# A change to a kernel

A Trainium2 kernel in Tile. Each change is traced through the code before it is run; then its result is given, and at the end why.

## The inputs

From the reference program:

~~~python
D_MODEL = 1024
BATCH = 1
SEQ = 256
DEPTH = 2
CHUNK = 64
HEAD_DIM = 64
ROT_DIM = HEAD_DIM // 4
ROPE_THETA = 500000.0
N_HEADS_A = 6
N_HEADS_B = 5
N_HEADS_C = 5
WIDTH_A = N_HEADS_A * HEAD_DIM
WIDTH_B = N_HEADS_B * HEAD_DIM
WIDTH_C = N_HEADS_C * HEAD_DIM
MIX_WIDTH = WIDTH_A + WIDTH_B + WIDTH_C
IDX_HEADS = 8
IDX_DIM = 64
TOPK_MAX = 256
PREV_CHUNKS = 8
BAND = (PREV_CHUNKS + 1) * CHUNK
REL_CLIP = 128
Q_BLOCK = 128
N_BRANCH = 3
FFN_HIDDEN = -(-8 * D_MODEL // (3 * 256)) * 256
RMS_EPS = 1e-6
FORGET_BIAS_LO = 2.0
FORGET_BIAS_HI = 6.0
SPLIT_SIZES = (WIDTH_A, WIDTH_A, WIDTH_A, IDX_HEADS * IDX_DIM, IDX_DIM, IDX_HEADS,
               3 * WIDTH_B, 3 * WIDTH_C, N_HEADS_C, N_BRANCH * D_MODEL)
IN_WIDTH = sum(SPLIT_SIZES)
kernel_name = 'hybrid_gated_streaming_encoder'
_drawn_inputs = setup_inputs
def setup_inputs(seed: int = 0) -> dict:
    key = jax.random.key(seed)
    ks = jax.random.split(key, 16)
    f32 = jnp.float32
    D = D_MODEL
    nrm = jax.random.normal
    x = nrm(ks[0], (BATCH, SEQ, D), f32)
    c = nrm(ks[1], (BATCH, D), f32)
    offset = jax.random.randint(ks[2], (BATCH, 1), 0, 4096, dtype=jnp.int32)
    positions = offset + jnp.arange(SEQ, dtype=jnp.int32)[None, :]
    ada_w = 0.5 * D ** -0.5 * nrm(ks[3], (DEPTH, D, 6 * D), f32)
    ada_b = 0.01 * nrm(ks[4], (DEPTH, 6 * D), f32)
    norm1_g = 1.0 + 0.05 * nrm(ks[5], (DEPTH, D), f32)
    w_in = D ** -0.5 * nrm(ks[6], (DEPTH, D, IN_WIDTH), f32)
    f_off = sum(SPLIT_SIZES[:8])
    forget_b = jax.random.uniform(ks[7], (DEPTH, N_HEADS_C), f32, FORGET_BIAS_LO, FORGET_BIAS_HI)
    b_in = (0.01 * nrm(ks[8], (DEPTH, IN_WIDTH), f32)).at[:, f_off:f_off + N_HEADS_C].add(forget_b)
    rel_bias = 0.5 * nrm(ks[9], (DEPTH, N_HEADS_B, 2 * REL_CLIP + 1), f32)
    w_branch = WIDTH_B ** -0.5 * nrm(ks[10], (DEPTH, MIX_WIDTH, D), f32)
    w_out = D ** -0.5 * nrm(ks[11], (DEPTH, D, D), f32)
    norm2_g = 1.0 + 0.05 * nrm(ks[12], (DEPTH, D), f32)
    w_ffn_in = D ** -0.5 * nrm(ks[13], (DEPTH, D, 2 * FFN_HIDDEN), f32)
    w_ffn_out = FFN_HIDDEN ** -0.5 * nrm(ks[14], (DEPTH, FFN_HIDDEN, D), f32)
    final_g = 1.0 + 0.05 * nrm(ks[15], (D,), f32)
    return {'x': x, 'c': c, 'positions': positions, 'ada_w': ada_w, 'ada_b': ada_b,
            'norm1_g': norm1_g, 'w_in': w_in, 'b_in': b_in, 'rel_bias': rel_bias,
            'w_branch': w_branch, 'w_out': w_out, 'norm2_g': norm2_g,
            'w_ffn_in': w_ffn_in, 'w_ffn_out': w_ffn_out, 'final_g': final_g}
def setup_inputs(seed=0):
    import zlib
    import numpy as np
    out = dict(_drawn_inputs(seed))
    spreads = {}
    factors = {'ada_b': 3.546, 'norm1_g': 3.352, 'rel_bias': 2.782}
    for name, (base, spread) in spreads.items():
        noise = np.random.default_rng([zlib.crc32(name.encode()), seed]).standard_normal(out[name].shape)
        drawn = base * np.exp(spread * noise) if base else spread * noise
        out[name] = __import__('jax').numpy.asarray(drawn.astype(out[name].dtype))
    for name, factor in factors.items():
        out[name] = (out[name] * factor).astype(out[name].dtype)
    return out
~~~

## The kernel

This version passes the check below. Parts that the changes do not touch are left out, as marked.

~~~python
import math
from contextlib import ExitStack
import numpy as np
import concourse.bass as bass
import concourse.tile as tile
from concourse import mybir
from concourse._compat import with_exitstack
from concourse.masks import make_identity
F32 = mybir.dt.float32
F32R = mybir.dt.float32r
I32 = mybir.dt.int32
AF = mybir.ActivationFunctionType
OP = mybir.AluOpType
PSUM = bass.MemoryType.PSUM
P = 128
D = 1024
S = 256
T = 2
DEPTH = 2
KT = D // P
HD = 64
FFN = 2816
FKT = FFN // P
W_A, W_BC = 384, 320
H_A, H_BC = 6, 5
IN_WIDTH = 6733
EPS = 1e-6
TOPK = 64
ROT, HALF = 16, 8
MASKED = -1e30
NOT_ADMITTED = -3.0e38
TAKEN = -3.3e38
O_QA, O_KA, O_VA, O_QI, O_KI = 0, 384, 768, 1152, 1664
O_B, O_C, O_F, O_G = 1736, 2696, 3656, 3661
IN_BLOCKS = [
# ... lines 36 to 39 left out
FFN_BLOCKS = [(o, min(512, FFN - o)) for o in range(0, FFN, 512)]
FFN_OUT_UNITS = [(k0, 4, cb) for k0 in range(0, FKT - 6, 4) for cb in range(2)] + [
    (k0, n, cb) for cb in range(2) for k0, n in ((FKT - 6, 4), (FKT - 2, 2))]
ADA_ORDER = ["sc1", "sh1", "g1", "sc2", "sh2", "g2"]
ADA_COL = {"sh1": 0, "sc1": 1, "g1": 2, "sh2": 3, "sc2": 4, "g2": 5}
BRANCH_ROWS = [(0, W_A), (W_A, W_BC), (W_A + W_BC, W_BC)]
def _in_offsets():
    off, out = 0, []
    for _, _, w in IN_BLOCKS:
        out.append(off)
        off += D * w
    return out, off
IN_OFF, IN_SIZE = _in_offsets()
@with_exitstack
def hybrid_encoder(ctx: ExitStack, tc: tile.TileContext, a):
    nc = tc.nc
    RAW_BUFS, SPLIT_BUFS = 3, 6
    const = ctx.enter_context(tc.tile_pool(name="const", bufs=1))
    mods = ctx.enter_context(tc.tile_pool(name="mods", bufs=2))
    rows = ctx.enter_context(tc.tile_pool(name="rows", bufs=1))
    rawp = ctx.enter_context(tc.tile_pool(name="rawp", bufs=RAW_BUFS))
    splitp = ctx.enter_context(tc.tile_pool(name="splitp", bufs=SPLIT_BUFS))
    work = ctx.enter_context(tc.tile_pool(name="work", bufs=2))
    small = ctx.enter_context(tc.tile_pool(name="small", bufs=4))
    psum = ctx.enter_context(tc.tile_pool(name="psum", bufs=1, space=PSUM))
    ctx.enter_context(tc.manual_schedule())
    def ps_gemm(w):
        return psum.tile([P, 512], F32, tag="g", name="ps_g", bufs=4)[:, :w]
    def ps_x():
        return psum.tile([P, 512], F32, tag="x", name="ps_x", bufs=4)
    def flat(src, off, dims):
        return bass.AP(tensor=src.tensor, offset=src.offset + off, ap=dims)
    plan = []
    st_load, st_item, st_piece = [0], [0], [0]
    raws, ready = {}, []
    pieces_out, pieces_done = [0], [0]
    def emit_load(i):
        it = plan[i]
        if it[0] == "w":
            _, src, off, nk, w = it
        else:
            _, l, name, cb, kg = it
            src, nk, w = a["ada_w"], 4, 512
            off = ((l * 6 + ADA_ORDER.index(name)) * 2 + cb) * 2 * P * 2048 + kg * P * 2048
        raw = rawp.tile([P, 4 * 512], F32, tag="raw", name="raw")
        nc.sync.dma_start(raw[:, :nk * w], flat(src, off, [[nk * w, P], [1, nk * w]]))
        raws[i] = raw
    def pump(limit=99):
        while st_load[0] < len(plan) and st_load[0] < st_item[0] + RAW_BUFS:
            emit_load(st_load[0])
            st_load[0] += 1
        while limit > 0 and st_item[0] < len(plan) and pieces_out[0] - pieces_done[0] < SPLIT_BUFS:
            i = st_item[0]
            it = plan[i]
            limit -= 1
            if it[0] == "w":
                _, src, off, nk, w = it
                k = st_piece[0]
                n = min(2, nk - k)
                hi = splitp.tile([P, 2 * 512], F32R, tag="whi", name="whi")[:, :n * w]
                lo = splitp.tile([P, 2 * 512], F32R, tag="wlo", name="wlo")[:, :n * w]
                r = raws[i][:, k * w:(k + n) * w]
                nc.scalar.activation(hi, r, AF.Copy)
                nc.vector.tensor_sub(lo, r, hi.bitcast(F32))
                ready.append((hi.rearrange("p (k w) -> p k w", w=w), lo.rearrange("p (k w) -> p k w", w=w), n))
                pieces_out[0] += 1
                st_piece[0] = k + n
                if st_piece[0] < nk:
                    continue
                st_piece[0] = 0
            else:
                ada_mac(*it[1:], raws[i])
            del raws[i]
            st_item[0] += 1
            while st_load[0] < len(plan) and st_load[0] < st_item[0] + RAW_BUFS:
                emit_load(st_load[0])
                st_load[0] += 1
    def get():
        while not ready:
            pump(1)
        return ready.pop(0)
    def done(n=1):
        pieces_done[0] += n
        pump()
    WINDOW = 2
    queue, active = [], []
    def tick():
        while len(active) < WINDOW and queue and not (queue[0] is None and active):
            g = queue.pop(0)
            if g is not None:
                active.append(g)
        for g in list(active):
            try:
                next(g)
            except StopIteration:
                active.remove(g)
    urgent = []
    def beat():
        for g in list(urgent):
            try:
                next(g)
            except StopIteration:
                urgent.remove(g)
        tick()
    def drain(flag=None):
        while (queue or active or urgent) if flag is None else not flag():
            beat()
    cond = const.tile([P, KT], F32, name="cond")
    nc.gpsimd.dma_start(cond, a["cT"])
    x_sb = []
    for t in range(T):
        xt = const.tile([P, D], F32, name=f"x{t}")
        nc.gpsimd.dma_start(xt, a["x"][t * P:(t + 1) * P, :])
        x_sb.append(xt)
    adab = const.tile([P, DEPTH, 6, KT], F32, name="adab")
    nc.gpsimd.dma_start(adab, a["ada_bT"])
    ngain = const.tile([P, DEPTH, 2, KT], F32, name="ngain")
    nc.gpsimd.dma_start(ngain, a["norm_gT"])
    posi = const.tile([P, T], I32, name="posi")
    nc.gpsimd.dma_start(posi, a["posT"])
    nc.scalar.activation(cond, cond, AF.Silu)
    ident = const.tile([P, P], F32, name="ident")
    make_identity(nc, ident)
    ones = const.tile([P, P], F32, name="ones")
    nc.vector.memset(ones, 1.0)
    neghalf = const.tile([P, 1], F32, name="neghalf")
    nc.vector.memset(neghalf, -0.5)
    tri = const.tile([P, P], F32, name="tri")
    causal = const.tile([P, 384], F32, name="causal")
    halfpi = const.tile([P, 1], F32, name="halfpi")
    cc = const.tile([P, T, ROT], F32, name="cc")
    sn = const.tile([P, T, HALF], F32, name="sn")
    nsn = const.tile([P, T, HALF], F32, name="nsn")
    def more_constants():
        nc.vector.memset(halfpi, math.pi / 2)
        nc.gpsimd.affine_select(out=tri, in_=ones, compare_op=OP.is_ge, fill=0.0, base=0,
                                pattern=[[1, P]], channel_multiplier=-1)
        nc.vector.memset(causal, 0.0)
        for o in (0, 256):
            nc.gpsimd.affine_select(out=causal[:, o:o + P], in_=causal[:, o:o + P], compare_op=OP.is_ge,
                                    fill=-MASKED, base=0, pattern=[[-1, P]], channel_multiplier=1)
    def rope_tables():
        inv = small.tile([P, HALF], F32, name="inv", bufs=1)
# ... lines 183 to 185 left out
        posf = small.tile([P, T], F32, name="posf", bufs=1)
        nc.vector.tensor_copy(posf, posi)
        r = small.tile([P, T, HALF], F32, name="ang", bufs=1)
# ... lines 189 to 191 left out
        k = small.tile([P, T, HALF], F32, name="kk", bufs=1)
        kh = small.tile([P, T, HALF], F32, name="kh", bufs=1)
# ... lines 194 to 199 left out
        for i in range(4):
            part = rest if i == 3 else math.floor(rest / 2.0 ** e) * 2.0 ** e
            rest -= part
            e -= 12
# ... lines 204 to 210 left out
        nc.vector.tensor_scalar(nsn, sn, -1.0, None, op0=OP.mult)
    def mm3(ps, lh, ll, wh, wl, start, stop):
        nc.tensor.matmul(ps, lh, wh, start=start, stop=False)
        nc.tensor.matmul(ps, lh, wl, start=False, stop=False)
        nc.tensor.matmul(ps, ll, wh, start=False, stop=stop)
    hT = [const.tile([P, T, KT, P], F32R, name=f"hT{i}") for i in range(2)]
    def evac_split(ps, hi, lo):
        nc.scalar.activation(hi, ps, AF.Copy)
        nc.vector.tensor_sub(lo, ps, hi.bitcast(F32))
    def part(i, t, g):
        return hT[i][:, t, g * 4:g * 4 + 4, :].rearrange("p k q -> p (k q)")
    mod, acc = {}, {}
    def ada_mac(l, name, cb, kg, r):
        if kg == 0:
            acc[0] = work.tile([P, 512], F32, tag="acc", name="acc")
        ac = acc[0]
        for k in range(4):
            s = cond[:, kg * 4 + k:kg * 4 + k + 1]
            wk = r[:, k * 512:(k + 1) * 512]
            if kg == 0 and k == 0:
                nc.vector.tensor_scalar(ac, wk, s, None, op0=OP.mult)
            else:
                nc.vector.scalar_tensor_tensor(ac, wk, s, ac, op0=OP.mult, op1=OP.add)
        if kg == 1:
            urgent.append(ada_sum(l, name, cb, ac))
    def ada_sum(l, name, cb, ac):
        yield
        if cb == 0:
            mod[l, name] = mods.tile([P, KT], F32, tag="m" + name, name="m" + name)
        m = mod[l, name][:, cb * 4:cb * 4 + 4]
        ps = ps_x()
        for j in range(4):
            nc.tensor.matmul(ps[:, j:j + 1], ac[:, j * P:(j + 1) * P], ones[:, 0:1], start=True, stop=True)
        nc.vector.tensor_add(m, ps[:, :4], adab[:, l, ADA_COL[name], cb * 4:cb * 4 + 4])
        if name[:2] == "sc":
            which = int(name[2]) - 1
            nc.vector.scalar_tensor_tensor(m, m, 1.0, ngain[:, l, which, cb * 4:cb * 4 + 4],
                                           op0=OP.add, op1=OP.mult)
        if name[0] != "g":
            return
        yield
        if cb == 0:
            mod[l, name + "row"] = rows.tile([P, D], F32, tag="grow", name="grow")
        ps = ps_x()
        for j in range(4):
            nc.tensor.transpose(ps[:, j * P:(j + 1) * P], m[:, j:j + 1].to_broadcast([P, P]), ident)
        nc.scalar.copy(mod[l, name + "row"][:, cb * 512:(cb + 1) * 512], ps)
    class Norm:
        def __init__(self, t, l=None, which=None):
            self.t, self.l, self.which = t, l, which
            self.sq = small.tile([P, 2], F32, name="sq")
            self.xn = work.tile([P, D], F32, tag="xn", name="xn")
        def square(self, cb):
            cs = slice(cb * 512, (cb + 1) * 512)
            nc.scalar.activation(self.xn[:, cs], x_sb[self.t][:, cs], AF.Square, accum_out=self.sq[:, cb:cb + 1])
        def rstd(self):
            v = small.tile([P, 1], F32, name="var")
            nc.gpsimd.tensor_tensor(v, self.sq[:, 0:1], self.sq[:, 1:2], op=OP.add)
            nc.gpsimd.tensor_scalar(v, v, 1.0 / D, EPS, op0=OP.mult, op1=OP.add)
            self.rs = small.tile([P, 1], F32, name="rs")
            nc.gpsimd.tensor_tensor(self.rs, v, neghalf, op=OP.pow)
        def scale(self):
            nc.vector.tensor_scalar(self.xn, x_sb[self.t], self.rs, None, op0=OP.mult)
        def transpose(self, g):
            ps = ps_x()
            for j in range(4):
                kt = g * 4 + j
                nc.tensor.transpose(ps[:, j * P:(j + 1) * P], self.xn[:, kt * P:(kt + 1) * P], ident)
            return ps
        def modulate(self, g, ps):
            sc, sh = mod[self.l, f"sc{self.which}"], mod[self.l, f"sh{self.which}"]
            h = work.tile([P, 512], F32, tag="h32", name="h32")
            for j in range(4):
                kt = g * 4 + j
                js = slice(j * P, (j + 1) * P)
                if j % 2:
                    nc.scalar.activation(h[:, js], ps[:, js], AF.Identity, bias=sh[:, kt:kt + 1],
                                         scale=sc[:, kt:kt + 1])
                else:
                    nc.vector.tensor_scalar(h[:, js], ps[:, js], sc[:, kt:kt + 1], sh[:, kt:kt + 1],
                                            op0=OP.mult, op1=OP.add)
# ... lines 292 to 294 left out
    def piece_mm(ps, t, kt0, pc, last, act=hT, beats=True):
        wh, wl, n = pc
        for k in range(n):
            kt = kt0 + k
            for tt in ((0, 1) if t is None else (t,)):
                mm3(ps[tt], act[0][:, tt, kt, :], act[1][:, tt, kt, :], wh[:, k], wl[:, k],
                    start=(kt == 0), stop=(kt == last))
            if beats:
                beat()
    def block(w):
        ps = [ps_gemm(w) for _ in range(T)]
        for p in range(4):
            piece_mm(ps, None, 2 * p, get(), KT - 1)
            done()
        return ps
    def residual(l, name, t, cb, ps):
        g = mod[l, name + "row"][:, cb * 512:(cb + 1) * 512]
        xs = x_sb[t][:, cb * 512:(cb + 1) * 512]
        tmp = work.tile([P, 512], F32, tag="tmp", name="tmp")
        nc.vector.tensor_mul(tmp, ps, g)
        nc.vector.tensor_add(xs, xs, tmp)
    def closing(l, name, pso, pcs, k0, last, act, norms, first_w):
        n = sum(pc[2] for pc in pcs[0])
        def run(t, cb, mid=None):
            kt = k0
            for i, pc in enumerate(pcs[cb]):
                piece_mm({t: pso[t, cb]}, t, kt, pc, last, act)
                kt += pc[2]
                if mid is not None and i == 0:
                    mid()
        run(0, 0)
        residual(l, name, 0, 0, pso[0, 0])
        norms[0].square(0)
        run(0, 1)
        residual(l, name, 0, 1, pso[0, 1])
        norms[0].square(1)
        norms[0].rstd()
        norms[0].scale()
        run(1, 0)
        done(len(pcs[0]))
        residual(l, name, 1, 0, pso[1, 0])
        norms[1].square(0)
        if first_w is None:
            norms[0].finish()
            run(1, 1)
            done(len(pcs[1]))
            residual(l, name, 1, 1, pso[1, 1])
            norms[1].square(1)
            norms[1].rstd()
            norms[1].finish()
            return None
        def mid():
            for g in range(2):
                norms[0].modulate(g, norms[0].transpose(g))
        run(1, 1, mid)
        done(len(pcs[1]))
        residual(l, name, 1, 1, pso[1, 1])
        norms[1].square(1)
        norms[1].rstd()
        norms[1].scale()
        ps = [ps_gemm(first_w) for _ in range(T)]
        held = []
        for p in range(4):
            held.append(get())
            piece_mm(ps, 0, 2 * p, held[p], KT - 1, beats=False)
            if p == 2:
                for g in range(2):
                    norms[1].modulate(g, norms[1].transpose(g))
        for p in range(4):
            piece_mm(ps, 1, 2 * p, held[p], KT - 1)
            done()
        return ps
    def mixer(l, ap, first):
        st = {}
        y = [work.tile([P, D], F32, tag="xn", name=f"y{t}") for t in range(T)]
        def bias_row(c0, w):
            b = work.tile([P, 512], F32, tag="brow", name="bias")[:, :w]
            nc.gpsimd.dma_start(b, flat(a["b_in"], l * IN_WIDTH + c0, [[0, P], [1, w]]))
            return b
        def rope(view, t):
            H = view.shape[1]
            xr = view[:, :, 0:ROT]
            ta = ap.tile([P, 8, ROT], F32, tag="ra", name="ra")[:, :H]
            tb = ap.tile([P, 8, ROT], F32, tag="rb", name="rb")[:, :H]
            def bc(v):
                return v[:, None, :].to_broadcast([P, H, v.shape[1]])
            nc.gpsimd.tensor_tensor(ta, xr, bc(cc[:, t]), op=OP.mult)
            nc.gpsimd.tensor_tensor(tb[:, :, :HALF], xr[:, :, HALF:], bc(nsn[:, t]), op=OP.mult)
            nc.gpsimd.tensor_tensor(tb[:, :, HALF:], xr[:, :, :HALF], bc(sn[:, t]), op=OP.mult)
            nc.gpsimd.tensor_tensor(xr, ta, tb, op=OP.add)
        def to_pairs(src, width, dst, scale):
            n = -(-width // P)
            for p0 in range(0, n, 2):
                m = min(2, n - p0)
                ps = ps_x()
                for j in range(m):
                    c = (p0 + j) * P
                    w = min(P, width - c)
                    for t in range(T):
                        nc.tensor.transpose(ps[:w, j * S + t * P:j * S + (t + 1) * P], src[t][:, c:c + w], ident)
                full = [j for j in range(m) if (p0 + j + 1) * P <= width]
                if full:
                    f = len(full)
                    nc.scalar.activation(dst[:, p0:p0 + f, :].rearrange("p a b -> p (a b)"), ps[:, :f * S],
                                         AF.Copy, scale=scale)
                if len(full) < m:
                    w = width - (p0 + m - 1) * P
                    nc.scalar.activation(dst[:w, p0 + m - 1, :], ps[:w, (m - 1) * S:m * S], AF.Copy, scale=scale)
                yield
        def biased(ps, w, b):
            out = []
            for t in range(T):
                pr = ap.tile([P, 512], F32, tag="pr", name="pr", bufs=4)
                nc.vector.tensor_add(pr[:, :w], ps[t], b)
                out.append(pr)
            return out
        def heads(v, H):
            return v.rearrange("p (h d) -> p h d", d=HD)
        def evac(name, w, ps, b):
            if name == "qi":
                pr = biased(ps, w, b)
                for t in range(T):
                    rope(heads(pr[t][:, :512], 8), t)
                yield
                yield
                yield
                st["qi"] = ap.tile([P, 5, S], F32, tag="qiW", name="qiT", bufs=1)[:, :4]
                yield from to_pairs(pr, 512, st["qi"], 1.0)
            elif name == "kwq":
                pr = biased(ps, w, b)
                kk, qb = [], []
                st["wi"] = ap.tile([P, T, 8], F32, name="wi", bufs=1)
                for t in range(T):
                    rope(heads(pr[t][:, :HD], 1), t)
                    k2 = ap.tile([P, P], F32, tag="k2", name="k2")
                    nc.gpsimd.tensor_copy(k2[:, :HD], pr[t][:, :HD])
                    nc.gpsimd.tensor_copy(k2[:, HD:], pr[t][:, :HD])
                    kk.append(k2)
                    nc.vector.tensor_scalar(st["wi"][:, t], pr[t][:, HD:HD + 8], 8 ** -0.5 * 64 ** -0.5, None,
                                            op0=OP.mult)
                    qb.append(pr[t][:, 72:72 + W_BC])
                yield
                st["qb"] = ap.tile([P, 3, S], F32, tag="qT", name="qT")
                yield from to_pairs(qb, W_BC, st["qb"], 0.125)
                yield
                st["ki"] = ap.tile([P, 1, S], F32, name="kiT", bufs=1)
                yield from to_pairs(kk, P, st["ki"], 1.0)
            elif name in ("qa", "ka", "kb", "qc", "kc"):
                pr = biased(ps, w, b)
                yield
                if name[1] == "a":
                    for t in range(T):
                        rope(heads(pr[t][:, :W_A], H_A), t)
                    yield
                    yield
                    yield
                dst = ap.tile([P, 3, S], F32, tag=name[0] + "T", name=name[0] + "T")
                yield from to_pairs(pr, w, dst, 0.125 if name[0] == "q" else 1.0)
                st[name] = dst
            elif name in ("va", "vb", "vf"):
                v = ap.tile([P, T, w], F32, name="v_" + name, bufs=1)
                for t in range(T):
                    nc.vector.tensor_add(v[:, t], ps[t], b)
                st[name] = v
            else:
                g = []
                for t in range(T):
                    gt = ap.tile([P, 512], F32, tag="gate", name="gate", bufs=5)
                    nc.vector.tensor_add(gt, ps[t], b)
                    g.append(gt)
                yield
                for t in range(T):
                    nc.scalar.activation(g[t], g[t], AF.Tanh, scale=0.5)
                st[name] = g
        def scores(q, k, h):
            j, r = h // 2, slice((h % 2) * HD, (h % 2) * HD + HD)
            jk = j if k.shape[1] > 1 else 0
            ps = ps_x()
            nc.tensor.matmul(ps[:, 0:P], q[r, j, 0:P], k[r, jk, 0:P], start=True, stop=True)
            nc.tensor.matmul(ps[:, P:3 * P], q[r, j, P:S], k[r, jk, :], start=True, stop=True)
            return ps
        REG = [slice(0, P), slice(P, 3 * P)]
        def idx_head(h):
            if h == 0:
                st["sc"] = ap.tile([P, 384], F32, name="sc", bufs=1)
            sc = st["sc"]
            ps = scores(st["qi"], st["ki"], h)
            re = ap.tile([P, 384], F32, tag="re", name="re")
            nc.scalar.activation(re, ps[:, :384], AF.Relu)
            yield
            for t in range(T):
                w = st["wi"][:, t, h:h + 1]
                if h == 0:
                    nc.vector.tensor_scalar(sc[:, REG[t]], re[:, REG[t]], w, None, op0=OP.mult)
                else:
                    nc.vector.scalar_tensor_tensor(sc[:, REG[t]], re[:, REG[t]], w, sc[:, REG[t]],
                                                   op0=OP.mult, op1=OP.add)
        def topk(t):
            sc = st["sc"]
            if t == 0:
                st["ma"] = ap.tile([P, 384], F32, name="ma", bufs=1)
                nc.gpsimd.memset(sc[0:HD, HD:P], NOT_ADMITTED)
                nc.gpsimd.memset(sc[0:HD, P + 192:P + 256], NOT_ADMITTED)
                yield
            for i in range(TOPK // 8):
                m8 = small.tile([P, 8], F32, name="m8")
                nc.vector.max(out=m8, in_=sc[:, REG[t]])
                nc.vector.match_replace(out=sc[:, REG[t]], in_to_replace=m8, in_values=sc[:, REG[t]],
                                        imm_value=TAKEN)
                if i % 2:
                    yield
            nc.vector.tensor_scalar(st["ma"][:, REG[t]], sc[:, REG[t]], (NOT_ADMITTED + TAKEN) / 2, MASKED,
                                    op0=OP.is_gt, op1=OP.mult)
        def load_rel():
            st["rel"] = ap.tile([P, H_BC, S], F32, tag="qiW", name="relW", bufs=1)
            nc.gpsimd.dma_start(st["rel"], flat(a["relW"], l * P * H_BC * S, [[H_BC * S, P], [1, H_BC * S]]))
            nc.gpsimd.memset(st["rel"][0:HD, :, 192:256], MASKED)
            return
            yield
        def forget():
            f = ap.tile([P, T, H_BC], F32, name="fl", bufs=1)
            nc.vector.tensor_copy(f, st["vf"][:, :, W_BC:W_BC + H_BC])
            ab = ap.tile([P, T, H_BC], F32, name="fa", bufs=1)
            nc.vector.scalar_tensor_tensor(ab, f, -1.0, f, op0=OP.mult, op1=OP.max)
            nc.scalar.activation(ab, ab, AF.Exp, scale=-1.0)
            nc.scalar.activation(ab, ab, AF.Ln, bias=1.0)
            yield
            yield
            nc.vector.scalar_tensor_tensor(f, f, 0.0, ab, op0=OP.min, op1=OP.subtract)
            yield
            ps = ps_x()
            nc.tensor.matmul(ps[:, 0:H_BC], tri, f[:, 0], start=True, stop=True)
            nc.tensor.matmul(ps[:, 8:8 + H_BC], ones, f[:, 0], start=True, stop=False)
            nc.tensor.matmul(ps[:, 8:8 + H_BC], tri, f[:, 1], start=False, stop=True)
            F = ap.tile([P, T, H_BC], F32, name="F", bufs=1)
            nc.vector.tensor_copy(F, ps[:, 0:16].rearrange("p (t h) -> p t h", t=T)[:, :, :H_BC])
            st["F"] = F
            yield
        def forget_bias(h):
            F = st["F"]
            ps = ps_x()
            for t in range(T):
                nc.tensor.transpose(ps[:, t * P:(t + 1) * P], F[:, t, h:h + 1].to_broadcast([P, P]), ident)
            b = ap.tile([P, 384], F32, tag="cb", name="cb")
            nc.vector.scalar_tensor_tensor(b[:, REG[0]], ps[:, 0:P], F[:, 0, h:h + 1], causal[:, REG[0]],
                                           op0=OP.subtract, op1=OP.add)
            nc.vector.scalar_tensor_tensor(b[:, REG[1]], ps[:, 0:S], F[:, 1, h:h + 1], causal[:, REG[1]],
                                           op0=OP.subtract, op1=OP.add)
            return b
        def head(br, h):
            q, k = st["q" + "abc"[br]], st["k" + "abc"[br]]
# ... lines 546 to 548 left out
            elif br == 1:
                bias = [st["rel"][:, h, P:S], st["rel"][:, h, :]]
            else:
                b = forget_bias(h)
                bias = [b[:, REG[0]], b[:, REG[1]]]
            if h == 0:
                st["o"] = ap.tile([P, T, W_A], F32, tag="o", name="o", bufs=1)
            o = st["o"]
            ps = scores(q, k, h)
            lg = ap.tile([P, 384], F32, tag="lg", name="lg")
            mx = small.tile([P, T], F32, name="mx")
            sm = small.tile([P, T], F32, name="sm")
            for t in range(T):
                nc.vector.tensor_tensor_reduce(out=lg[:, REG[t]], in0=ps[:, REG[t]], in1=bias[t], scale=1.0,
                                               scalar=-3.0e38, op0=OP.subtract if br == 2 else OP.add, op1=OP.max,
                                               accum_out=mx[:, t:t + 1])
            nc.vector.tensor_scalar(mx, mx, -1.0, None, op0=OP.mult)
            for t in range(T):
                nc.scalar.activation(lg[:, REG[t]], lg[:, REG[t]], AF.Exp, bias=mx[:, t:t + 1],
                                     accum_out=sm[:, t:t + 1])
            yield
            yield
            pt = ps_x()
            for i in range(3):
                nc.tensor.transpose(pt[:, i * P:(i + 1) * P], lg[:, i * P:(i + 1) * P], ident)
            pT = ap.tile([P, 384], F32, tag="pT", name="pT")
            nc.scalar.copy(pT, pt[:, :384])
            nc.vector.reciprocal(sm, sm)
            yield
            vs = slice(h * HD, (h + 1) * HD)
            nc.tensor.matmul(pt[:, 384:448], pT[:, 0:P], v[:, 0, vs], start=True, stop=True)
            nc.tensor.matmul(pt[:, 448:512], pT[:, P:2 * P], v[:, 0, vs], start=True, stop=False)
            nc.tensor.matmul(pt[:, 448:512], pT[:, 2 * P:], v[:, 1, vs], start=False, stop=True)
            nc.vector.tensor_mul(o[:, :, vs], pt[:, 384:512].rearrange("p (t d) -> p t d", t=T),
                                 sm[:, :, None].to_broadcast([P, T, HD]))
        def finish(br):
            yield
            o = st["o"]
            width = W_A if br == 0 else W_BC
            oh = ap.tile([P, 3, S], F32R, tag="oh", name="oh")
            ol = ap.tile([P, 3, S], F32R, tag="ol", name="ol")
            for c in range(3):
                w = min(P, width - c * P)
                ps = ps_x()
                for t in range(T):
                    nc.tensor.transpose(ps[:w, t * P:(t + 1) * P], o[:, t, c * P:c * P + w], ident)
                evac_split(ps[:w, :S], oh[:w, c], ol[:w, c])
                yield
            st["oT", br] = (oh, ol)
        def branch(br, cb):
            oh, ol = st["oT", br]
            width = W_A if br == 0 else W_BC
            cs = slice(cb * 512, (cb + 1) * 512)
            g = st[f"g{br * 2 + cb}"]
            ps = [ps_gemm(512) for _ in range(T)]
            pcs = [get(), get()]
            for t in range(T):
                for c in range(3):
                    wh, wl, _ = pcs[c // 2]
                    w = min(P, width - c * P)
                    mm3(ps[t], oh[:w, c, t * P:(t + 1) * P], ol[:w, c, t * P:(t + 1) * P],
                        wh[:w, c % 2], wl[:w, c % 2], start=(c == 0), stop=(c == 2))
                if br == 0:
                    nc.vector.scalar_tensor_tensor(y[t][:, cs], g[t], 1.0, ps[t], op0=OP.add, op1=OP.mult)
                else:
                    nc.vector.scalar_tensor_tensor(g[t], g[t], 1.0, ps[t], op0=OP.add, op1=OP.mult)
                    nc.vector.tensor_add(y[t][:, cs], y[t][:, cs], g[t])
                beat()
            done(2)
        def y_T(cb, t):
            ps = ps_x()
            for j in range(4):
                c = (cb * 4 + j) * P
                nc.tensor.transpose(ps[:, j * P:(j + 1) * P], y[t][:, c:c + P], ident)
            half = work.tile([P, 512], F32, tag="h32", name="h32")
            nc.vector.tensor_scalar(half, ps, 0.5, None, op0=OP.mult)
            hi, lo = part(0, t, cb), part(1, t, cb)
            nc.scalar.activation(hi, half, AF.Copy)
            nc.vector.tensor_sub(lo, half, hi.bitcast(F32))
        at = {
            1: [None] + [(idx_head, h) for h in range(8)] + [None, (topk, 0), (topk, 1)],
            4: [None, (load_rel,)] + [(head, 0, h) for h in range(6)] + [None, (finish, 0)],
            6: [None] + [(head, 1, h) for h in range(5)] + [None, (finish, 1)],
            9: [None, (forget,), None] + [(head, 2, h) for h in range(5)] + [None, (finish, 2)],
        }
        bias = {0: bias_row(IN_BLOCKS[0][1], IN_BLOCKS[0][2])}
        def later(f, args):
            yield from f(*args)
        def settled():
            return not urgent
        for i, (name, c0, w) in enumerate(IN_BLOCKS):
            if i + 1 < len(IN_BLOCKS):
                bias[i + 1] = bias_row(IN_BLOCKS[i + 1][1], IN_BLOCKS[i + 1][2])
            ps = first.pop(0) if first else block(w)
            e = evac(name, w, ps, bias.pop(i))
            next(e, None)
            urgent.append(e)
            if i in at:
                queue.append(wait_for(list(urgent)))
                queue.extend(None if q is None else later(q[0], q[1:]) for q in at[i])
            if name in ("g1", "g3"):
                br = int(name[1]) // 2
# ... lines 651 to 654 left out
        for cb in range(2):
# ... lines 656 to 661 left out
        for kg in range(2):
            for cb in range(2):
                for p in range(2):
                    pc = get()
                    if kg == 1:
                        pcs[cb].append(pc)
                        continue
                    if p == 0:
# ... lines 670 to 676 left out
        norms = [Norm(t, l, 2) for t in range(T)]
        return closing(l, "g1", pso, pcs, 4, KT - 1, hT, norms, FFN_BLOCKS[0][1])
    def wait_for(gens):
        while any(g in urgent for g in gens):
            yield
    def ffn(l, fp, first, next_w, norms_of):
        aT = [fp.tile([P, T, FKT, P], F32R, name=f"aT{i}", bufs=1) for i in range(2)]
        def act(c0, w, psg, psu, sg):
            for t in range(T):
                nc.vector.tensor_mul(sg[t], sg[t], psu[t])
            yield
            k0 = c0 // P
            for t in range(T):
                pt = ps_x()
                for j in range(w // P):
                    nc.tensor.transpose(pt[:, j * P:(j + 1) * P], sg[t][:, j * P:(j + 1) * P], ident)
                evac_split(pt[:, :w], aT[0][:, t, k0:k0 + w // P, :].rearrange("p k q -> p (k q)"),
                           aT[1][:, t, k0:k0 + w // P, :].rearrange("p k q -> p (k q)"))
                yield
        for c0, w in FFN_BLOCKS:
            ps = first.pop(0) if first else block(w)
            sg = []
            for t in range(T):
                g = fp.tile([P, 512], F32, tag="sg", name="sg", bufs=4)[:, :w]
                nc.scalar.activation(g, ps[t], AF.Silu)
                sg.append(g)
            psu = block(w)
            e = act(c0, w, ps, psu, sg)
            next(e)
            urgent.append(e)
        pso = {}
        pcs = {0: [], 1: []}
        for k0, nk, cb in FFN_OUT_UNITS:
            for p in range(0, nk, 2):
                pc = get()
                if k0 >= FKT - 6:
                    pcs[cb].append(pc)
                    continue
                if k0 == 0 and p == 0:
                    pso[0, cb], pso[1, cb] = ps_gemm(512), ps_gemm(512)
                piece_mm({t: pso[t, cb] for t in range(T)}, None, k0 + p, pc, FKT - 1, aT)
                done()
        drain()
        return closing(l, "g2", pso, pcs, FKT - 6, FKT - 1, aT, norms_of(), next_w)
    def ada_items(l, names):
        return [("ada", l, n, cb, kg) for n in names for cb in range(2) for kg in range(2)]
    def mix(ws, adas, skip):
        out, n = [], len(ws)
        todo = list(adas)
        for i, w in enumerate(ws):
            out.append(w)
            want = len(adas) * (i + 1 - skip) // max(1, n - 2 * skip)
            while todo and len(adas) - len(todo) < want:
                out.append(todo.pop(0))
        return out + todo
    def in_unit(l, i, kg):
        w = IN_BLOCKS[i][2]
        return ("w", a["w_in"], l * IN_SIZE + IN_OFF[i] + kg * P * 4 * w, 4, w)
    def mixer_units(l):
        ws = []
        for i, (name, _, w) in enumerate(IN_BLOCKS):
            ws += [in_unit(l, i, kg) for kg in range(2)]
            brs = [int(name[1]) // 2] if name in ("g1", "g3", "g5") else []
            ws += [("w", a["w_branch"], ((l * 3 + br) * 2 + cb) * P * 1536, 3, 512) for br in brs for cb in range(2)]
        ws += [("w", a["w_out"], (l * 4 + cb * 2 + kg) * P * 2048, 4, 512) for kg in range(2) for cb in range(2)]
        return ws
    def ffn_units(l):
        ws, off = [], l * 2 * D * FFN
        for _, w in FFN_BLOCKS:
            for _ in range(2):
                ws += [("w", a["w_ffn_in"], off + kg * P * 4 * w, 4, w) for kg in range(2)]
                off += D * w
        off = l * FFN * D
        for k0, nk, cb in FFN_OUT_UNITS:
            ws.append(("w", a["w_ffn_out"], off + k0 * P * D + cb * nk * P * 512, nk, 512))
        return ws
    start = [("ada", 0, n, cb, kg) for cb in range(2) for n in ("sc1", "sh1") for kg in range(2)]
    ws = mixer_units(0)
# ... lines 755 to 760 left out
        def finish(self):
            for cb in range(2):
                cs = slice(cb * 512, (cb + 1) * 512)
                nc.vector.scalar_tensor_tensor(self.xn[:, cs], x_sb[self.t][:, cs], self.rs, gain[:, cs],
                                               op0=OP.mult, op1=OP.mult)
                nc.sync.dma_start(a["out"][self.t * P:(self.t + 1) * P, cs], self.xn[:, cs])
        def scale(self):
            pass
# ... lines 769 to 771 left out
        for cb in range(2):
# ... lines 773 to 779 left out
    for t in range(T):
        norms[t].modulate(0, xps[t, 0])
    first = [[ps_gemm(IN_BLOCKS[i][2]) for _ in range(T)] for i in range(2)]
    pump(4)
    pump(4)
    for i in range(2):
        for p in range(2):
            piece_mm(first[i], None, 2 * p, get(), KT - 1, beats=False)
    xps = {(t, 1): norms[t].transpose(1) for t in range(T)}
    drain()
# ... lines 790 to 793 left out
    for i in range(2):
        for p in range(2):
            piece_mm(first[i], None, 4 + 2 * p, get(), KT - 1)
            done()
    for l in range(DEPTH):
        with tc.tile_pool(name=f"mix{l}", bufs=2) as ap:
            ps = mixer(l, ap, first)
        first = [ps]
        last = l + 1 == DEPTH
        with tc.tile_pool(name=f"ffn{l}", bufs=2) as fp:
            if last:
                gain = fp.tile([P, D], F32, name="gain", bufs=1)
                nc.gpsimd.dma_start(gain, flat(a["final_g"], 0, [[0, P], [1, D]]))
                ffn(l, fp, first, None, lambda: [Final(t) for t in range(T)])
            else:
                ps = ffn(l, fp, first, IN_BLOCKS[0][2], lambda: [Norm(t, l + 1, 1) for t in range(T)])
                first = [ps]
def _blocks(w, cols):
    out = []
    for c0, n in cols:
        b = w[:, c0:c0 + n].reshape(-1, P, n)
        for k0 in range(0, b.shape[0], 4):
            out.append(b[k0:k0 + 4].transpose(1, 0, 2).ravel())
    return np.concatenate(out)
# ... lines 818 to 854 left out
def kernel(**inputs):
    import concourse.bacc as bacc
    from concourse.bass_utils import run_bass_kernel_spmd
    arrays = _layout(inputs)
    nc = bacc.Bacc("TRN2", target_bir_lowering=False, num_devices=1)
    aps = {k: nc.dram_tensor(f"in_{k}_dram", v.shape, mybir.dt.from_np(v.dtype), kind="ExternalInput").ap()
           for k, v in arrays.items()}
    aps["out"] = nc.dram_tensor("out_0_dram", (S, D), F32, kind="ExternalOutput").ap()
    with tile.TileContext(nc) as tc:
        hybrid_encoder(tc, aps)
    r = run_bass_kernel_spmd(nc, [{f"in_{k}_dram": v for k, v in arrays.items()}], core_ids=[0])
    return r.results[0]["out_0_dram"].reshape(1, S, D)
~~~

## The check

Each version is built for the chip and then run in the instruction-level simulator with its race detector on. The run must end, and the outputs must be finite and agree with the reference within bounds. A version can fail by a data race, a semaphore race, a deadlock, NaN or inf, wrong values, a read of memory that it has not written, or a refusal by the build. The simulator fills memory that was never written with NaN and refuses most reads of bytes that still belong to an earlier tile. Tile gives a tile its slot at its first write; tiles of one tag take their slots in the order in which the code first writes them, while other ready work may be reordered; a deadlock over slots is found when the kernel is built. The race detector takes semaphore waits and drains, with what follows from them, as order. Queue order serves between TensorE's matmuls and transposes, except in the row-tile case below; on another engine it does not order a compute instruction's write after an earlier compute instruction's read, whatever the distance. It also counts as data races, when nothing orders them, two engines on one PSUM bank and 32-partition quadrant, reads included; two matmuls from different row tiles of one tiling mode into one bank and quadrant; and two Pool instructions in which different Q7 cores both read or both write the same 16 partitions, the cores being counted from each operand's start partition. A wait on an engine's compute instruction covers its earlier compute instructions. Most reads of SBUF or PSUM bytes last written under another tensor's name are refused, padding included.

## Change 1, to the kernel above

~~~diff
--- before.py
+++ after.py
@@ -121,29 +121,29 @@
     def done(n=1):
         pieces_done[0] += n
         pump()
-    WINDOW = 2
-    queue, active = [], []
-    def tick():
+    WINDOW = 3
+    clock = [0.0]
+    queue, active, urgent = [], [], []
+    def advance(gens):
+        for e in list(gens):
+            if clock[0] >= e[1]:
+                try:
+                    e[1] = clock[0] + next(e[0])
+                except StopIteration:
+                    gens.remove(e)
+    def beat(ns):
+        clock[0] += ns
+        advance(urgent)
         while len(active) < WINDOW and queue and not (queue[0] is None and active):
             g = queue.pop(0)
             if g is not None:
-                active.append(g)
-        for g in list(active):
-            try:
-                next(g)
-            except StopIteration:
-                active.remove(g)
-    urgent = []
-    def beat():
-        for g in list(urgent):
-            try:
-                next(g)
-            except StopIteration:
-                urgent.remove(g)
-        tick()
+                active.append([g, clock[0]])
+        advance(active)
+    def spawn(g, first=0.0):
+        urgent.append([g, clock[0] + first])
     def drain(flag=None):
         while (queue or active or urgent) if flag is None else not flag():
-            beat()
+            beat(1000.0)
     cond = const.tile([P, KT], F32, name="cond")
     nc.gpsimd.dma_start(cond, a["cT"])
     x_sb = []
@@ -232,9 +232,8 @@
             else:
                 nc.vector.scalar_tensor_tensor(ac, wk, s, ac, op0=OP.mult, op1=OP.add)
         if kg == 1:
-            urgent.append(ada_sum(l, name, cb, ac))
+            spawn(ada_sum(l, name, cb, ac), 3000)
     def ada_sum(l, name, cb, ac):
-        yield
         if cb == 0:
             mod[l, name] = mods.tile([P, KT], F32, tag="m" + name, name="m" + name)
         m = mod[l, name][:, cb * 4:cb * 4 + 4]
@@ -248,7 +247,7 @@
                                            op0=OP.add, op1=OP.mult)
         if name[0] != "g":
             return
-        yield
+        yield 2500
         if cb == 0:
             mod[l, name + "row"] = rows.tile([P, D], F32, tag="grow", name="grow")
         ps = ps_x()
@@ -300,7 +299,7 @@
                 mm3(ps[tt], act[0][:, tt, kt, :], act[1][:, tt, kt, :], wh[:, k], wl[:, k],
                     start=(kt == 0), stop=(kt == last))
             if beats:
-                beat()
+                beat((3 if t is not None else 6) * wh.shape[2] * 0.42)
     def block(w):
         ps = [ps_gemm(w) for _ in range(T)]
         for p in range(4):
@@ -400,7 +399,7 @@
                 if len(full) < m:
                     w = width - (p0 + m - 1) * P
                     nc.scalar.activation(dst[:w, p0 + m - 1, :], ps[:w, (m - 1) * S:m * S], AF.Copy, scale=scale)
-                yield
+                yield 1000
         def biased(ps, w, b):
             out = []
             for t in range(T):
@@ -415,9 +414,7 @@
                 pr = biased(ps, w, b)
                 for t in range(T):
                     rope(heads(pr[t][:, :512], 8), t)
-                yield
-                yield
-                yield
+                yield 6000
                 st["qi"] = ap.tile([P, 5, S], F32, tag="qiW", name="qiT", bufs=1)[:, :4]
                 yield from to_pairs(pr, 512, st["qi"], 1.0)
             elif name == "kwq":
@@ -433,21 +430,20 @@
                     nc.vector.tensor_scalar(st["wi"][:, t], pr[t][:, HD:HD + 8], 8 ** -0.5 * 64 ** -0.5, None,
                                             op0=OP.mult)
                     qb.append(pr[t][:, 72:72 + W_BC])
-                yield
+                yield 4000
                 st["qb"] = ap.tile([P, 3, S], F32, tag="qT", name="qT")
                 yield from to_pairs(qb, W_BC, st["qb"], 0.125)
-                yield
+                yield 2000
                 st["ki"] = ap.tile([P, 1, S], F32, name="kiT", bufs=1)
                 yield from to_pairs(kk, P, st["ki"], 1.0)
             elif name in ("qa", "ka", "kb", "qc", "kc"):
                 pr = biased(ps, w, b)
-                yield
                 if name[1] == "a":
                     for t in range(T):
                         rope(heads(pr[t][:, :W_A], H_A), t)
-                    yield
-                    yield
-                    yield
+                    yield 6000
+                else:
+                    yield 3500
                 dst = ap.tile([P, 3, S], F32, tag=name[0] + "T", name=name[0] + "T")
                 yield from to_pairs(pr, w, dst, 0.125 if name[0] == "q" else 1.0)
                 st[name] = dst
@@ -462,7 +458,7 @@
                     gt = ap.tile([P, 512], F32, tag="gate", name="gate", bufs=5)
                     nc.vector.tensor_add(gt, ps[t], b)
                     g.append(gt)
-                yield
+                yield 3000
                 for t in range(T):
                     nc.scalar.activation(g[t], g[t], AF.Tanh, scale=0.5)
                 st[name] = g
@@ -479,9 +475,9 @@
                 st["sc"] = ap.tile([P, 384], F32, name="sc", bufs=1)
             sc = st["sc"]
             ps = scores(st["qi"], st["ki"], h)
-            re = ap.tile([P, 384], F32, tag="re", name="re")
+            re = ap.tile([P, 384], F32, tag="lg", name="re", bufs=WINDOW)
             nc.scalar.activation(re, ps[:, :384], AF.Relu)
-            yield
+            yield 2000
             for t in range(T):
                 w = st["wi"][:, t, h:h + 1]
                 if h == 0:
@@ -495,22 +491,21 @@
                 st["ma"] = ap.tile([P, 384], F32, name="ma", bufs=1)
                 nc.gpsimd.memset(sc[0:HD, HD:P], NOT_ADMITTED)
                 nc.gpsimd.memset(sc[0:HD, P + 192:P + 256], NOT_ADMITTED)
-                yield
+                yield 1500
             for i in range(TOPK // 8):
                 m8 = small.tile([P, 8], F32, name="m8")
                 nc.vector.max(out=m8, in_=sc[:, REG[t]])
                 nc.vector.match_replace(out=sc[:, REG[t]], in_to_replace=m8, in_values=sc[:, REG[t]],
                                         imm_value=TAKEN)
                 if i % 2:
-                    yield
+                    yield 1500
             nc.vector.tensor_scalar(st["ma"][:, REG[t]], sc[:, REG[t]], (NOT_ADMITTED + TAKEN) / 2, MASKED,
                                     op0=OP.is_gt, op1=OP.mult)
         def load_rel():
             st["rel"] = ap.tile([P, H_BC, S], F32, tag="qiW", name="relW", bufs=1)
             nc.gpsimd.dma_start(st["rel"], flat(a["relW"], l * P * H_BC * S, [[H_BC * S, P], [1, H_BC * S]]))
             nc.gpsimd.memset(st["rel"][0:HD, :, 192:256], MASKED)
-            return
-            yield
+            yield 0
         def forget():
             f = ap.tile([P, T, H_BC], F32, name="fl", bufs=1)
             nc.vector.tensor_copy(f, st["vf"][:, :, W_BC:W_BC + H_BC])
@@ -518,10 +513,9 @@
             nc.vector.scalar_tensor_tensor(ab, f, -1.0, f, op0=OP.mult, op1=OP.max)
             nc.scalar.activation(ab, ab, AF.Exp, scale=-1.0)
             nc.scalar.activation(ab, ab, AF.Ln, bias=1.0)
-            yield
-            yield
+            yield 6000
             nc.vector.scalar_tensor_tensor(f, f, 0.0, ab, op0=OP.min, op1=OP.subtract)
-            yield
+            yield 3000
             ps = ps_x()
             nc.tensor.matmul(ps[:, 0:H_BC], tri, f[:, 0], start=True, stop=True)
             nc.tensor.matmul(ps[:, 8:8 + H_BC], ones, f[:, 0], start=True, stop=False)
@@ -529,7 +523,7 @@
             F = ap.tile([P, T, H_BC], F32, name="F", bufs=1)
             nc.vector.tensor_copy(F, ps[:, 0:16].rearrange("p (t h) -> p t h", t=T)[:, :, :H_BC])
             st["F"] = F
-            yield
+            yield 3000
         def forget_bias(h):
             F = st["F"]
             ps = ps_x()
@@ -555,7 +549,7 @@
                 st["o"] = ap.tile([P, T, W_A], F32, tag="o", name="o", bufs=1)
             o = st["o"]
             ps = scores(q, k, h)
-            lg = ap.tile([P, 384], F32, tag="lg", name="lg")
+            lg = ap.tile([P, 384], F32, tag="lg", name="lg", bufs=WINDOW)
             mx = small.tile([P, T], F32, name="mx")
             sm = small.tile([P, T], F32, name="sm")
             for t in range(T):
@@ -566,15 +560,14 @@
             for t in range(T):
                 nc.scalar.activation(lg[:, REG[t]], lg[:, REG[t]], AF.Exp, bias=mx[:, t:t + 1],
                                      accum_out=sm[:, t:t + 1])
-            yield
-            yield
+            yield 4000
             pt = ps_x()
             for i in range(3):
                 nc.tensor.transpose(pt[:, i * P:(i + 1) * P], lg[:, i * P:(i + 1) * P], ident)
-            pT = ap.tile([P, 384], F32, tag="pT", name="pT")
+            pT = lg
             nc.scalar.copy(pT, pt[:, :384])
             nc.vector.reciprocal(sm, sm)
-            yield
+            yield 2500
             vs = slice(h * HD, (h + 1) * HD)
             nc.tensor.matmul(pt[:, 384:448], pT[:, 0:P], v[:, 0, vs], start=True, stop=True)
             nc.tensor.matmul(pt[:, 448:512], pT[:, P:2 * P], v[:, 0, vs], start=True, stop=False)
@@ -582,7 +575,7 @@
             nc.vector.tensor_mul(o[:, :, vs], pt[:, 384:512].rearrange("p (t d) -> p t d", t=T),
                                  sm[:, :, None].to_broadcast([P, T, HD]))
         def finish(br):
-            yield
+            yield 2500
             o = st["o"]
             width = W_A if br == 0 else W_BC
             oh = ap.tile([P, 3, S], F32R, tag="oh", name="oh")
@@ -593,7 +586,7 @@
                 for t in range(T):
                     nc.tensor.transpose(ps[:w, t * P:(t + 1) * P], o[:, t, c * P:c * P + w], ident)
                 evac_split(ps[:w, :S], oh[:w, c], ol[:w, c])
-                yield
+                yield 500
             st["oT", br] = (oh, ol)
         def branch(br, cb):
             oh, ol = st["oT", br]
@@ -613,7 +606,7 @@
                 else:
                     nc.vector.scalar_tensor_tensor(g[t], g[t], 1.0, ps[t], op0=OP.add, op1=OP.mult)
                     nc.vector.tensor_add(y[t][:, cs], y[t][:, cs], g[t])
-                beat()
+                beat(9 * 215)
             done(2)
         def y_T(cb, t):
             ps = ps_x()
@@ -641,10 +634,11 @@
                 bias[i + 1] = bias_row(IN_BLOCKS[i + 1][1], IN_BLOCKS[i + 1][2])
             ps = first.pop(0) if first else block(w)
             e = evac(name, w, ps, bias.pop(i))
-            next(e, None)
-            urgent.append(e)
+            d = next(e, None)
+            if d is not None:
+                spawn(e, d)
             if i in at:
-                queue.append(wait_for(list(urgent)))
+                queue.append(wait_for([u[0] for u in urgent]))
                 queue.extend(None if q is None else later(q[0], q[1:]) for q in at[i])
             if name in ("g1", "g3"):
                 br = int(name[1]) // 2
@@ -677,14 +671,14 @@
         norms = [Norm(t, l, 2) for t in range(T)]
         return closing(l, "g1", pso, pcs, 4, KT - 1, hT, norms, FFN_BLOCKS[0][1])
     def wait_for(gens):
-        while any(g in urgent for g in gens):
-            yield
+        while any(g is u[0] for g in gens for u in urgent):
+            yield 0
     def ffn(l, fp, first, next_w, norms_of):
         aT = [fp.tile([P, T, FKT, P], F32R, name=f"aT{i}", bufs=1) for i in range(2)]
         def act(c0, w, psg, psu, sg):
             for t in range(T):
                 nc.vector.tensor_mul(sg[t], sg[t], psu[t])
-            yield
+            yield 4000
             k0 = c0 // P
             for t in range(T):
                 pt = ps_x()
@@ -692,7 +686,7 @@
                     nc.tensor.transpose(pt[:, j * P:(j + 1) * P], sg[t][:, j * P:(j + 1) * P], ident)
                 evac_split(pt[:, :w], aT[0][:, t, k0:k0 + w // P, :].rearrange("p k q -> p (k q)"),
                            aT[1][:, t, k0:k0 + w // P, :].rearrange("p k q -> p (k q)"))
-                yield
+                yield 1000
         for c0, w in FFN_BLOCKS:
             ps = first.pop(0) if first else block(w)
             sg = []
@@ -702,8 +696,7 @@
                 sg.append(g)
             psu = block(w)
             e = act(c0, w, ps, psu, sg)
-            next(e)
-            urgent.append(e)
+            spawn(e, next(e))
         pso = {}
         pcs = {0: [], 1: []}
         for k0, nk, cb in FFN_OUT_UNITS:
~~~

### Trace

1. The hunks, in order.
 - `WINDOW` goes from 2 to 3. `beat(ns)` advances a clock, and `advance` resumes entries `[gen, due]`. `spawn` fills `urgent`, and `drain` beats 1000.
 - `ada_sum` is spawned 3000 later. It touches tags acc, m*, grow and x.
 - `piece_mm` beats by its matmul time.
 - `to_pairs`, `evac`, `forget`, `finish`, `act` and `topk` yield numbers. Tags pr, qT, kT, qiW and gate see new timing.
 - `re` joins tag `lg`, bufs 3. `lg` gets bufs 3, and `pT = lg`.
 - `load_rel` yields 0. `branch` beats 1935. The block loop and `wait_for` adapt to the entries.

2. Can a generator return None and break `clock[0] + next(e[0])`? Every printed yield that reaches `advance` now carries a number, and `to_pairs` passes 1000 on. The `va`/`vb`/`vf` path of `evac` ends at once, so `next(e, None)` is None and `if d is not None` skips it. `later` forwards numbers. In `ffn`, `act` yields 4000 first. Closed for the printed lines. The omitted mixer lines hold the drains before the branches and are not guessed at.

3. Tag `lg`. A `re` is read one yield later; a `lg` is read up to the end of `head`. Each active entry holds at most one, and `len(active) < WINDOW` gives at most three against bufs 3. The `None` entries separate idx, topk and head. Shape is [128, 384] F32 everywhere. Five old buffers beyond `lg`'s first one (two re, one lg, two pT) become two, so space shrinks by 3 x 1536 bytes. Closed.

4. `pT = lg`. `nc.tensor.transpose(pt[...], lg[...])` reads all three blocks, then `nc.scalar.copy(pT, pt[:, :384])` overwrites them. TensorE reads and ScalarE writes are on different engines, but it is one tile, so the write-after-read dependency is tracked, and the copy also needs the transposes' PSUM result. The matmuls then read `pT` after the copy. `sm` was already written by the Exp. Closed.

5. PSUM tag x, bufs 4. `pt` lives across `yield 2500`. Three heads can hold three, and the fourth slot must serve everything else. `scores`, `forget_bias`, `to_pairs`, `ada_sum`, `finish` and `act` each emit all reads of their tile before yielding. A starting head holds no `pt` yet, so two are held there. `forget_bias` has emitted its reads before `scores` writes. In `closing`, `transpose` is followed at once by `modulate`. The maximum is 4. The PSUM matmul into columns 384:512 and the copy of 0:384 share a bank, but they are one tile and are serialised. Closed.

6. Other per-head tags. `mx` and `sm` have 4 slots for 3 heads. `cb` has 2 slots, and each is read in the step that writes it, so three starts in one beat use them one after another. `o` has one slot: `finish(br)` lies between `None` entries, so its reads precede the next branch's first write. Closed.

7. Do the idx sums keep their order? Heads 0, 1, 2 start in one beat, are due together, and `advance` walks the list in order, so h = 0 writes `sc` first. In topk, `topk(0)` emits both memsets before `topk(1)` starts in the same beat. Closed.

8. Tag pr, bufs 4, layer 0. The keys of `at` force blocks 0-1 to be qi/kwq, 2-4 qa/ka/va, 5-6 kb/vb, 7-9 qc/kc/vf. Blocks 0 and 1 come without beats and take all four slots. A beat of block 2 is 6 * 384 * 0.42 = 968. qi is due at 6000: beat 7 (6774) emits pair 1, and pair 2 is due at 7774, after beat 8 (7741). So qi still holds two slots when qa's `biased` writes. kwq is due at 4000: beat 5 emits qb's first chunk and beat 7 its second, the last read of its `pr`; the k2 copies and `wi` came earlier. Its two slots are free. Does qa need qi's slots in turn? Slots come from a free pool at first write, so it takes kwq's. At ka's write (beat 16), only qa (second pair at beat 17) still holds. Layer 1 has kwq written at its beat 8 with only qi held. Closed, with a small margin.

9. Tag qT, bufs 2: qb, qa, qc. qc must be written after `head(0,5)` has emitted its `scores`, the last read of qa, because qb lives until branch 1. Beats are counted from block 2.
 - kwq's evac ends at beat 14. idx starts at 15, 19 and 23, ending at 26. topk runs 27 to 37.
 - Beat 38 starts `load_rel`, head 0 and head 1. Head 2 starts at 40. Beats of 320-wide blocks are 806, so 4000 takes 5 beats and 2500 takes 4: heads 0 and 1 end at 47, head 2 at 49.
 - Heads 3 and 4 start at 48, head 5 at 50.
 - qc is block 7 at the earliest, ending at beat 48. Its `yield 3500` ends at beat 53.
 Beat 50 comes before 53, so qa is free. In the old version qc was written about beat 49 with qb unread by later heads, so taking whichever slot is free is what that version needed too. Closed, by three beats.

10. Tag kT: kc is written about beat 61, after ka's last read at 50. Tag qiW, bufs 1: `rel` is written at beat 38, qi last read at 23. Closed.

11. Tag acc, bufs 2. `ada_sum` n must be emitted before acc n+2 is written, three ada items after its spawn. After the start, `mix` puts about one ada item per three weight items, most of four matmul beats, far more than 3000. At the start, the second cb's four items make two accs, and the printed `drain()` follows. Tag grow, bufs 1: the g2 row now comes later relative to closing g1, which is the safe direction; whether the g1 row is in place rests on drains partly left out. In `ffn`, `drain()` precedes `closing`.

12. FFN tag sg, bufs 4: the last block (w = 256, 645 per beat) allocates 8 beats after act 4 was spawned. That act may have one t left, but it holds only two slots. `gate` tiles: Tanh is now 3000 late, and `branch` reads `st["g.."]`, set only after it; the drains before the branches are left out. `vf`, `F` and `ab` keep their order.

13. Weighing. No printed line leads to a race, an unwritten read or a slot cycle. The riskiest new access is qc's first write into tag qT; head(0,5)'s start at beat 50, before beat 53, closes it. Next is pr, closed by kwq's second qb chunk at beat 7. The remaining doubt is in the omitted drains. The forecast is a pass.

Verdict before the run: it passes the check (chance of passing: 82 in 100).

### Result

The version passed the check.

## Why change 1 passed

A near version deadlocked:

~~~text
DeadlockException: Deadlock detected!
Tile raw_741 (needed by I-742, InstDMACopy from kernel.py::85) is waiting for a slot of tag 'raw' (without tag= or offset=, a tile's tag is its name) of pool 'rawp' (bufs=3); all of that tag's slots are held by raw_567, raw_619, raw_684.
Tile re_729 (needed by I-730, InstActivation from kernel.py::479) is waiting for a slot of tag 're' (without tag= or offset=, a tile's tag is its name) of pool 'mix0' (bufs=2); all of that tag's slots are held by re_719, re_724.
[cut]
~~~

From that version to this one:

~~~diff
--- before.py
+++ after.py
@@ -476,5 +476,5 @@
             sc = st["sc"]
             ps = scores(st["qi"], st["ki"], h)
-            re = ap.tile([P, 384], F32, tag="re", name="re")
+            re = ap.tile([P, 384], F32, tag="lg", name="re", bufs=WINDOW)
             nc.scalar.activation(re, ps[:, :384], AF.Relu)
             yield 2000
@@ -550,5 +550,5 @@
             o = st["o"]
             ps = scores(q, k, h)
-            lg = ap.tile([P, 384], F32, tag="lg", name="lg")
+            lg = ap.tile([P, 384], F32, tag="lg", name="lg", bufs=WINDOW)
             mx = small.tile([P, T], F32, name="mx")
             sm = small.tile([P, T], F32, name="sm")
@@ -565,5 +565,5 @@
             for i in range(3):
                 nc.tensor.transpose(pt[:, i * P:(i + 1) * P], lg[:, i * P:(i + 1) * P], ident)
-            pT = ap.tile([P, 384], F32, tag="pT", name="pT")
+            pT = lg
             nc.scalar.copy(pT, pt[:, :384])
             nc.vector.reciprocal(sm, sm)
~~~

The riskiest spot is `WINDOW = 3`. Three `idx_head` generators can start in one beat. Each writes its `re` and yields before emitting the vector operations that read it. So three tiles are live before any last read stands in the code. The rule, given with the check, is that a tag's tiles are first written in code order; under `tc.manual_schedule()` a third first write placed before the first tile's readers needs a third slot where those readers wait, directly or through their engine's order, for work written after it on its engine.

Here `re` and `lg` share tag `lg` with `bufs=WINDOW`. At most three entries are active, each holding one such tile, and a `None` in the queue waits for `active` to empty, keeping indexer and heads apart.

The near version gave `re` the pool's two buffers. Its message shows `re_729` waiting while `re_719` and `re_724` hold both; these are likely heads 2, 0 and 1. The `raw_741` wait is likely its consequence: the stalled Activation also holds back the work that would free `raw` slots.

By the same count two `lg` slots are too few for three heads, since `lg` lives across `yield 4000`, and two `pT` slots are too few across `yield 2500` when three heads overlap there (neither shown in the message). `pT = lg` removes the second tag; the copy overwrites `lg` only after the transposes whose PSUM result it reads.

On a chip. No chip run of this version is shown, and a pass in the simulator leaves that open.

The trace in hindsight. The forecast was right. Step 3 decided it: one tile per active entry, at most three, against `bufs=WINDOW`; the near version's message confirms that count. Recounting gives six old buffers and three new ones, so 3 x 1536 bytes saved holds. The beat counts in steps 8 and 9 also hold: 968 per beat, kwq's second chunk at beat 7, head 5 starting at beat 50 against qc's write at 53. 

Step 11's rate of "about one ada item per three weight items", its start-up order and its `grow` point rest on left-out lines, as do the drains doubted in step 13. The pass settles these doubts for the build and the simulator only. The trace named `qT` as riskiest, but the near version's run points at the shared tag of step 3.

To carry over. When a change raises the number of interleaved generators, count for each tag the tiles written before a yield and read after it, and check that its `bufs` covers every generator that can be active at once.
